# A change to a kernel

A Trainium2 kernel in raw Bass. Each change is traced through the code before it is run; then its result is given, and at the end why.

## The inputs

From the reference program:

~~~python
D_MODEL = 1024
BATCH = 1
SEQ = 256
DEPTH = 2
N_A_LAYERS = DEPTH // 2
N_B_LAYERS = DEPTH - N_A_LAYERS
RMS_EPS = 1e-6
RET_HEADS = D_MODEL // 256
RET_QK_DIM = D_MODEL // RET_HEADS
RET_V_DIM = 2 * D_MODEL // RET_HEADS
RET_IN_WIDTH = 6 * D_MODEL
RET_CHUNK = 128
RET_ROT_BASE = 10000.0
GN_EPS = 1e-6
ATT_HEADS = 16
ATT_HEAD_DIM = D_MODEL // ATT_HEADS
DIL_GROUPS = ((128, 1), (512, 4), (2048, 16))
N_GROUPS = 3
ATT_BLOCK = 128
ROPE_THETA = 500000.0
ROPE_DIMS = ATT_HEAD_DIM // 4
Q_WIDTH = N_GROUPS * ATT_HEADS * ATT_HEAD_DIM
D_FF = 2816
CONV_WIDTH = 3
MEM_LEN = 256
EPS = 1e-6
GLA_HEADS = 4
GLA_DV = 96
GLA_DK = 48
GLA_QK = GLA_HEADS * GLA_DK
GLA_WIDTH = GLA_HEADS * GLA_DV
GLA_GATE_RANK = 16
GLA_TAU = 16.0
GLA_CHUNK = 64
CONV_WIDTH_2 = 256
CONV_K = 3
MLA_HEADS = 6
MLA_NOPE = 64
MLA_ROPE = 32
MLA_V = 64
MLA_Q_RANK = 256
MLA_KV_RANK = 256
MLA_WIDTH = MLA_HEADS * MLA_V
ROPE_BASE = 10000.0
Q_BLOCK = 128
D_MIX = GLA_WIDTH + CONV_WIDTH_2 + MLA_WIDTH
def setup_inputs(seed=0):
    out = dict(first_inputs(seed))
    for name, value in second_inputs(seed + 1).items():
        if name != "x":
            out[name + "_2"] = value
    return out
def setup_inputs(seed=0):
    import zlib
    import numpy as np
    out = dict(_drawn_inputs(seed))
    spreads = {}
    factors = {'kv_norm': 3.264,
     'norm_ffn_post': 2.89,
     'ffn_conv_b': 2.833,
     'norm_mix_2': 4.492,
     'gla_b_gate_2': 44.078,
     'gla_norm_2': 64.0,
     'mla_q_norm_2': 8.0,
     'mla_kv_norm_2': 8.0,
     'norm_xattn_2': 29.041,
     'norm_mem_2': 27.652,
     'norm_final_2': 7.945}
    for name, (base, spread) in spreads.items():
        noise = np.random.default_rng([zlib.crc32(name.encode()), seed]).standard_normal(out[name].shape)
        drawn = base * np.exp(spread * noise) if base else spread * noise
        out[name] = __import__('jax').numpy.asarray(drawn.astype(out[name].dtype))
    for name, factor in factors.items():
        out[name] = (out[name] * factor).astype(out[name].dtype)
    return out
~~~

## The kernel

This version passes the check below. Parts that the changes do not touch are left out, as marked.

~~~python
from contextlib import ExitStack
import numpy as np
import concourse.bass as bass
from concourse import mybir
ALU = mybir.AluOpType
ACT = mybir.ActivationFunctionType
F32 = mybir.dt.float32
F32R = mybir.dt.float32r
I32 = mybir.dt.int32
AX_X = mybir.AxisListType.X
P = 128
SEQ = 256
NT = SEQ // P
D = 1024
KD = D // P
DEPTH = 2
RET_HEADS, RET_QK, RET_V = 4, 256, 512
RET_KT = RET_HEADS * RET_V // P
ATT_HEADS, ATT_HD, GROUPS = 16, 64, ((128, 1), (512, 4), (2048, 16))
# ... lines 20 to 30 stand in the diff
FF_TILES = D_FF // P
UPS = FF_TILES // 2
ROPE_AT, MEM_AT = 4, UPS - 3
MEM_LEN = 256
GLA_H, GLA_DK, GLA_DV, GLA_C, GLA_RANK, GLA_TAU = 4, 48, 96, 64, 16, 16.0
# ... lines 36 to 40 left out
MQK = NOPE + MROPE
# ... lines 42 to 49 left out
NEG = -1.0e30
SPLITS = (GQK, GQK, GV, GLA_RANK, GV, CONV, CONV, CONV, CONV, RANK, RANK, MROPE, MLA_W)
CUT = np.cumsum((0,) + SPLITS)
# ... lines 53 to 57 left out
def weight_blocks():
    r = np.arange
    blocks = []
# ... lines 61 to 65 left out
    def ffn(layer):
        for i in range(FF_TILES):
            cols = np.concatenate([r(P) + i * P + half * D_FF for half in range(2)])
            blocks.append(("block", "ffn_w_up", layer, cols, r(KD)))
            if i % 2 and i > 1:
                blocks.append(("out", "ffn_w_down", layer, r(D), r(2) + i - 3))
        blocks.append(("out", "ffn_w_down", layer, r(D), r(2) + 2 * (UPS - 1)))
# ... lines 73 to 81 stand in the diff
    part = lambda *ps: np.concatenate([r(CUT[p], CUT[p + 1]) for p in ps])
    pairs = lambda p, q: np.concatenate([r(P) + CUT[s] + u * P for u in range(2) for s in (p, q)])
    mem = r(MEM_H * MEM_HD)
    for l in range(DEPTH):
        blocks.append(("block", "mem_wk_2", l, mem, r(KD)))
        for cols in (part(9, 10), part(0, 1, 3), part(2)):
            blocks.append(("block", "w_in_2", l, cols, r(KD)))
# ... lines 89 to 92 left out
        for cols in (part(11, 12), part(4), pairs(5, 7), pairs(6, 8)):
# ... lines 94 to 101 left out
    chunks, starts, at = [], [], 0
    for kind, name, layer, cols, ks in weight_blocks():
# ... lines 104 to 109 left out
COLS = {}
# ... lines 111 to 115 left out
    COLS[_name] = _at
    _at += _n
NCOLS = _at
def shape_tables():
# ... lines 120 to 122 left out
    ident = np.eye(P, dtype=f)
    log_gamma = np.log(f(1.0) - f(2.0) ** (f(-5.0) - np.arange(RET_HEADS, dtype=f))).astype(f)
    diff = (np.arange(SEQ)[None, :] - tok[:, None]).astype(f)
    decay = [np.where(diff >= 0, np.exp(np.maximum(diff, 0) * g), 0).astype(f) * f(RET_QK ** -0.5) for g in log_gamma]
    inv = (f(1.0) / (f(10000.0) ** np.linspace(0.0, 1.0, RET_QK // 2, dtype=f))).astype(f)
# ... lines 128 to 141 stand in the diff
        t = np.concatenate([t, t], axis=1).astype(f)[place].reshape(NT, P, 1, ROPE_DIMS)
        return np.broadcast_to(t, (NT, P, ITEMS, ROPE_DIMS)).transpose(1, 0, 2, 3).reshape(P, -1)
    dil = np.concatenate(masks + [by_token(np.cos(ang)), by_token(np.sin(ang))], axis=1)
    causal = [np.where((tok[:, None] + qt * P) >= np.arange((qt + 1) * P)[None, :], f(0), f(NEG)).astype(f) for qt in range(NT)]
    same = (tok[:, None] // GLA_C) == (tok[None, :] // GLA_C)
    upto = (same & (tok[:, None] <= tok[None, :])).astype(f)
    after = (same & (tok[:, None] > tok[None, :])).astype(f)
# ... lines 149 to 151 left out
def hybrid_stack(nc, x_in, wstream, cols_d, rows_in, gate_in, mem_in, pos_in, ident_d, ret_in, dil_in, sec_in, out):
    chunks, starts, _ = chunk_plan()
# ... lines 154 to 156 left out
    with ctx:
        def sb(name, shape, dt=F32):
            return ctx.enter_context(nc.sbuf_tensor(name, shape, dt))
        def sem(name):
            return ctx.enter_context(nc.semaphore(name))
# ... lines 162 to 167 left out
        ahi, alo = ahl[:, :, 0, :], ahl[:, :, 1, :]
        bhi = sb("bhi", [P, 2 * KD, SEQ], F32R)
        blo = sb("blo", [P, 2 * KD, SEQ], F32R)
        ident = sb("ident", [P, P])
        cols = sb("cols", [P, NCOLS])
# ... lines 173 to 190 left out
        x_sq, x_rstd, ph_rstd = stat[:, 78:80], stat[:, 80:82], stat[:, 82:84]
# ... lines 192 to 196 left out
        pair = ctx.enter_context(nc.psum_tensor("pair", [P, 2, 2, 512], F32))
        bank = ctx.enter_context(nc.psum_tensor("bank", [P, 4, 512], F32))
# ... lines 199 to 224 left out
        d_v = [cut(1536 + i * 768, NT, PW) for i in range(2)]
        d_t = cut(3072, ITEMS, SEQ)
        d_p = [cut(4608 + i * NT * DIL_W, NT * DIL_W) for i in range(2)]
        d_pt = [cut(6912 + i * NT * DIL_W, NT * DIL_W) for i in range(2)]
# ... lines 229 to 231 left out
        d_mask = tables[:, 0:NT * DIL_W]
# ... lines 233 to 257 left out
        upto, after = tables[:, 384:512], tables[:, 512:640]
# ... lines 259 to 280 left out
        drained_a = [sem(f"drained_by_act{i}") for i in range(2)]
# ... lines 282 to 290 left out
        dve_step, act_step = sem("dve_step"), sem("act_step")
# ... lines 292 to 299 left out
        max_ready, exp_done, p_turned = sem("max_ready"), sem("exp_done"), sem("p_turned")
        pt_act, pt_dve = sem("pt_by_act"), sem("pt_by_dve")
# ... lines 302 to 311 left out
        q_hi, q_lo = sem("q_hi"), sem("q_lo")
        o_split = sem("o_split")
# ... lines 314 to 324 left out
            def at(self, what):
                return self.n.get(what, 0)
            def next_block(self, reader):
                p = self.block % 2
                before = dict(self.by[p])
                self.block += 1
                self.by[p][reader] += 1
                return p, self.by[p][reader], before
        def part_count(c, at):
            return sum(len(ps) - 1 for ps in FIRST_PARTS[:c]) + FIRST_PARTS[c].index(at) + 1
# ... lines 335 to 338 left out
        post_scratch = cut(10000, NT, D)
        LAST = ATT_HEADS - 1
# ... lines 341 to 346 stand in the diff
            return 0 if h == MEM_H - 1 else 3
        def mix_base(l):
            return RET_HEADS + (l + 1) * MLA_H + l * MEM_H
        block = ctx.enter_context(nc.Block())
        @block.sync
        def _(sp):
            sp.dma_start(ident[:, :], ident_d).then_inc(ident_in, 16)
# ... lines 354 to 356 left out
            for c, cuts in enumerate(FIRST_PARTS):
                src = wstream[starts[c]:starts[c] + P * width[c]].rearrange("(p n) -> p n", p=P)
                for a, b in zip(cuts, cuts[1:]):
                    sp.dma_start(raw[:, c, a:b], src[:, a:b]).then_inc(w_landed[c] if b == CW else part_in[n], 16)
                    n += 1
            def load(c, ahead=0, offset=0):
                if c >= RAW:
                    sp.wait_ge(lo_ready, ahead + (c - RAW + 1))
                src = wstream[bass.ds(offset + starts[c], P * width[c])].rearrange("(p n) -> p n", p=P)
                sp.dma_start(raw[:, c % RAW, 0:width[c]], src).then_inc(w_landed[c % RAW], 16)
            for c in range(len(FIRST_PARTS), RAW):
                load(c)
            sp.dma_start(cols[:, DEPTH * KD:], cols_d[:, DEPTH * KD:]).then_inc(cols_in_sem, 16)
# ... lines 370 to 390 left out
        def _(pool):
# ... lines 392 to 465 left out
            for l in range(DEPTH):
# ... lines 467 to 473 left out
                for f in range(2):
                    pool.tensor_scalar(c_o[:, f, :], c_u[:, f, :], cols[:, cw + f * 3 + 2:cw + f * 3 + 3], None, ALU.mult).then_inc(conv_pool, 1)
# ... lines 476 to 497 left out
        def _(pe):
            w = Walk()
            def product(out_ap, lhi, llo, rhi, rlo, first, last):
                pe.matmul(out_ap, lhi, rhi, start=first, stop=False, skip_group_check=True)
                pe.matmul(out_ap, lhi, rlo, start=False, stop=False, skip_group_check=True)
                return pe.matmul(out_ap, llo, rhi, start=False, stop=last, skip_group_check=True)
            def begin_block(reader):
                p, _, before = w.next_block(reader)
                if before["a"]:
                    pe.wait_ge(drained_a[p], before["a"])
                if before["v"]:
                    pe.wait_ge(drained_v[p], before["v"])
# ... lines 510 to 518 stand in the diff
                    c = w.chunk
                    pe.wait_ge(lo_ready, c + 1)
                    slot = c % RING
                    for step, s in (("high", 0), ("high", 1), ("low", 0), ("high", 2), ("low", 1), ("high", 3), ("low", 2), ("low", 3)):
                        k = 4 * half + s
                        (high_row if step == "high" else low_row)(k)
                        sl = slice(s * wd, (s + 1) * wd)
                        for t in range(NT):
                            o = pair[:, p, t, 0:wd]
                            if step == "high":
                                pe.matmul(o, tile(bhi[:, k, :], t), whi[:, slot, sl], start=k == 0, stop=False, skip_group_check=True)
                                pe.matmul(o, tile(bhi[:, k, :], t), wlo[:, slot, sl], start=False, stop=False, skip_group_check=True)
                            else:
                                mm = pe.matmul(o, tile(blo[:, k, :], t), whi[:, slot, sl], start=False, stop=k == KD - 1, skip_group_check=True)
                        if step == "high" and k == 1:
                            last_turned()
                    mm.then_inc(chunk_used, 1)
                    w.chunk += 1
            def tokens(reader, hi, lo, k0=0, lhs_ready=None, between=(), tile=in_order):
                p = begin_block(reader)
                name, layer, cs, ks = chunks[w.chunk]
                wd = len(cs)
                left = (KD if len(ks) == 4 else len(ks))
                k = 0
                between = list(between)
                while k < left:
                    c = w.chunk
                    pe.wait_ge(lo_ready, c + 1)
                    slot = c % RING
                    for s in range(len(ks)):
                        if lhs_ready is not None and s % 2 == 0:
                            lhs_ready(k, k + 2)
                        sl = slice(s * wd, (s + 1) * wd)
                        for t in range(NT):
                            mm = product(pair[:, p, t, 0:wd], tile(hi[:, k0 + k, :], t), tile(lo[:, k0 + k, :], t),
                                         whi[:, slot, sl], wlo[:, slot, sl], k == 0, k == left - 1)
                        k += 1
                        if s == len(ks) - 1:
                            mm.then_inc(chunk_used, 1)
                        if s % 2 and between:
                            between.pop(0)()
                    w.chunk += 1
            def features(reader, hi, lo, k0=0, lhs_ready=None, between=()):
                p = begin_block(reader)
                between = list(between)
# ... lines 564 to 597 left out
            def up_tile(held=None, between=(), merged=True):
                p = begin_block("v")
                between = list(between)
# ... lines 601 to 668 left out
            def summed_in_pairs(second_free=None):
                into, sums_read[:] = [], []
                for t in range(NT):
                    if t and second_free is not None:
                        p, _, earlier = w.next_block("v")
# ... lines 674 to 757 left out
            def spread_rows():
                pe.wait_ge(x_rstd_ready, w.up("x_rstd", NT))
                for t in range(NT):
                    mm = pe.matmul(bank[:, 0, t * P:(t + 1) * P], x_rstd[:, t:t + 1].to_broadcast([P, P]), ident[:, :], start=True, stop=True)
                mm.then_inc(rstd_spread, 1)
                w.up("spread")
# ... lines 764 to 774 stand in the diff
            for _ in range(WARM_UP):
                pe.matmul(bank[:, 0, 0:P], xn[:, 0, 0:P], xn[:, 0, 0:P], start=True, stop=True)
# ... lines 777 to 790 left out
            def ret_mix(h):
                pe.wait_ge(masked, 2 * (h + 1))
                pe.wait_ge(drained_a[r_vpair[h][0]], r_vpair[h][1])
# ... lines 794 to 826 left out
            def ffn(l):
                held = []
# ... lines 829 to 844 left out
            def dil_turn(b):
                pe.wait_ge(roped, 4 * (b + 1))
                if b:
                    pe.wait_ge(pt_act, 2 * b)
                    pe.wait_ge(pt_dve, 2 * b)
                for r in range(3):
                    for i in range(2):
                        src, tile = (d_k, 2 * r + i) if 2 * r + i < 3 else (d_q, 2 * r + i - 3)
                        for t in range(NT):
# ... lines 854 to 861 stand in the diff
                if h == 0:
                    pe.wait_ge(qk_out, 3 * (b + 1))
                elif n < LAST:
                    pe.wait_ge(pt_act, n)
                    pe.wait_ge(pt_dve, n)
# ... lines 867 to 885 stand in the diff
                pe.wait_ge(pt_dve, 2 * (b + 1))
                pe.wait_ge(drained_a[d_vpair[b][0]], d_vpair[b][1])
# ... lines 888 to 901 stand in the diff
            pe.wait_ge(post_ready, 2 + 4)
            held = []
            turn_rows(added, (0, 2, 0), aside, held)
            d_vpair = {}
            for b in range(PAIRS):
# ... lines 907 to 914 left out
                    at[9] = lambda c=c: dil_scores(c, 1)
                if b >= 2:
                    at[0] = lambda c=b - 2: dil_pturn(c, 1)
# ... lines 918 to 932 stand in the diff
            steps = [lambda: dil_pturn(c - 1, 1), lambda: (dil_mix(c - 1), dil_turn(c)), lambda: (dil_scores(c, 0), dil_scores(c, 1)),
                     nothing]
            for i in range(2):
                pe.wait_ge(o_split, 2 * (i + 1))
                to_model(bhi, blo, (KD + 2 * i, KD + 2 * i + 1), i == 0, False, into, steps[2 * i:2 * i + 2],
# ... lines 938 to 946 left out
            pe.wait_ge(o_split, 6)
# ... lines 948 to 954 left out
            pe.wait_ge(o_split, 7)
# ... lines 956 to 960 left out
            pe.wait_ge(o_split, 8)
# ... lines 962 to 972 left out
            for l in range(DEPTH):
# ... lines 974 to 1006 left out
                def gla_sums():
# ... lines 1008 to 1011 left out
                    for h in range(GLA_H):
                        for i, c in enumerate((1, 2)):
                            rows = slice((c % 2) * GLA_C, (c % 2 + 1) * GLA_C)
# ... lines 1015 to 1235 left out
        def _(act):
# ... lines 1237 to 1241 left out
            def first_hi(c, i):
# ... lines 1243 to 1246 left out
                if b == CW:
                    act.wait_ge(part_hi, part_count(c, a))
                    act.activation(warm, half[:, 0:1], ACT.Copy).then_inc(hi_ready, 1)
            def split_hi(c):
                while split[0] <= min(c + RING, NCH - 1):
# ... lines 1252 to 1255 left out
                    act.activation(whi[:, n % RING, 0:width[n]], raw[:, n % RAW, 0:width[n]], ACT.Copy).then_inc(hi_ready, 1)
# ... lines 1257 to 1275 left out
            def post_squares(in_pairs=False):
# ... lines 1277 to 1279 left out
                for t, sums in enumerate((first, last)):
                    for nb in range(2):
                        if t and nb:
                            act.wait_ge(chunk_used, w.chunk)
                        else:
# ... lines 1285 to 1303 stand in the diff
                if scale is None:
                    ins = act.activation(dst, pair[:, p, :, 0:wd], func)
                else:
                    for t in range(NT):
                        ins = act.activation(dst[:, t, :], pair[:, p, t, 0:wd], func, scale=scale[:, t:t + 1])
                ins.then_inc(drained_a[p], 1)
            def spread_row(squared=False):
                act.wait_ge(rstd_spread, w.up("spread"))
                if squared:
                    act.activation(rstd_sq, bank[:, 0, 0:SEQ], ACT.Square).then_inc(act_step, 1)
                act.activation(rstd_row[:, :], bank[:, 0, 0:SEQ], ACT.Copy).then_inc(spread_out, 1)
            def x_scale_ready():
                act.wait_ge(x_rstd_ready, w.up("x_rstd", NT))
# ... lines 1317 to 1331 left out
            def ret_out(h):
                k0 = 4 * h
# ... lines 1334 to 1362 left out
            def mem_out(l, half):
                p, n, _ = w.next_block("v")
# ... lines 1365 to 1378 left out
            def ffn(l):
# ... lines 1380 to 1386 left out
                for i in range(FF_TILES):
                    j = i // 2
                    passed()
                    p, n, _ = w.next_block("v")
# ... lines 1391 to 1396 left out
                    elif i < FF_TILES - 1:
                        at = fc + i * 4
                        act.wait_ge(gate_scaled, w.up("gate"))
                        act.activation(f_conv[i % 2], f_gate[i % 2], ACT.Identity,
                                       bias=cols[:, at + 3:at + 4], scale=cols[:, at + 2:at + 3]).then_inc(conv_base, 1)
# ... lines 1402 to 1427 left out
                        mem_out(0, 1)
                        catch_up()
# ... lines 1430 to 1441 stand in the diff
            row_squares(added)
            def qk_copy(b):
                for r in range(3):
                    act.wait_ge(qk_turned, 3 * b + r + 1)
                    act.activation(d_t[:, 2 * r:2 * r + 2, :], bank[:, r, :], ACT.Copy).then_inc(qk_out, 1)
            def dil_exp(b, h):
# ... lines 1448 to 1450 left out
                for qt, sl in enumerate((slice(0, DIL_W), slice(DIL_W, 2 * DIL_W))):
                    act.activation(d_p[n % 2][:, sl], d_p[n % 2][:, sl], ACT.Exp, bias=shift[:, qt:qt + 1],
                                   scale=ATT_HD ** -0.5, accum_out=total[:, qt:qt + 1]).then_inc(exp_done, 1)
            def dil_pt(b, h):
# ... lines 1455 to 1460 stand in the diff
                    dil_pt(b - 2, 1)
                used(1)
# ... lines 1463 to 1465 left out
                if b == 0:
                    used(1)
                    act.wait_ge(rstd_spread, w.up("spread"))
                    act.activation(ph_rstd, bank[:, 0, 0:NT], ACT.Copy).then_inc(spread_out, 1)
                    act.wait_ge(spread_out, w.at("spread"))
                read_block(d_k, PW, scale=ph_rstd)
                if b:
                    dil_exp(c, 0)
# ... lines 1474 to 1480 stand in the diff
                if b:
                    dil_exp(c, 1)
                passed()
                read_block(d_q, PW, scale=ph_rstd)
# ... lines 1485 to 1499 left out
            def summed(t):
                if t == 1:
                    w.chunk += 1
                p, n, _ = w.next_block("v")
                act.wait_ge(drained_v[p], n)
            for l in range(DEPTH):
# ... lines 1506 to 1511 left out
                p, n, _ = w.next_block("a")
                act.activation(e_kT.rearrange("p (a b) m -> p a (b m)", a=2), pair[:, p, :, :], ACT.Copy).then_inc(drained_a[p], 1)
# ... lines 1514 to 1519 left out
                p, n, _ = w.next_block("v")
# ... lines 1521 to 1552 left out
                p, n, _ = w.next_block("a")
# ... lines 1554 to 1577 left out
                p, n, _ = w.next_block("a")
# ... lines 1579 to 1638 left out
                p, n, _ = w.next_block("v")
# ... lines 1640 to 1653 left out
                p, n, _ = w.next_block("a")
                act.activation(e_v[:, :, 0:2 * MEM_HD], pair[:, p, :, 0:2 * MEM_HD], ACT.Copy).then_inc(drained_a[p], 1)
                catch_up()
                p, n, _ = w.next_block("a")
# ... lines 1658 to 1690 left out
                p, n, _ = w.next_block("a")
# ... lines 1692 to 1706 left out
            act.activation(post_scratch[:, 0, :], x[:, 0, :], ACT.Square, scale=D ** -0.5, accum_out=x_sq[:, 0:1]).then_inc(x_ssq, 1)
            act.wait_ge(x_half, 4 * 3 + 2 * DEPTH)
            act.activation(post_scratch[:, 1, 0:D // 2], x[:, 1, 0:D // 2], ACT.Square, scale=D ** -0.5, accum_out=sq_sum[:, 0:1]).then_inc(x_ssq, 1)
            summed(1)
            act.activation(post_scratch[:, 1, D // 2:D], x[:, 1, D // 2:D], ACT.Square, scale=D ** -0.5, accum_out=sq_sum[:, 1:2]).then_inc(x_ssq, 1)
            act.wait_ge(gained, 1)
            act.wait_ge(x_rstd_ready, w.up("x_rstd", NT))
            act.activation(xn[:, 1, 0:D // 2], xn[:, 1, 0:D // 2], ACT.Copy, scale=x_rstd[:, 1:2]).then_inc(scaled, 1)
# ... lines 1715 to 1717 left out
        def _(dve):
            w = Walk()
            split = [len(FIRST_PARTS)]
            def split_lo(c):
                while split[0] <= min(c + RING, NCH - 1):
                    n = split[0]
                    dve.wait_ge(hi_ready, n + 1)
                    dve.tensor_tensor(wlo[:, n % RING, 0:width[n]], raw[:, n % RAW, 0:width[n]],
                                      whi[:, n % RING, 0:width[n]].bitcast(F32), ALU.subtract).then_inc(lo_ready, 1)
# ... lines 1727 to 1735 left out
            def catch_up():
                split_lo(w.chunk - 1)
# ... lines 1738 to 1759 stand in the diff
                gains = gain_row[:, :].rearrange("p (n c) -> p n c", n=2)
                xg = xn[:, :, :].rearrange("p t (n c) -> p t n c", n=2)
                sums, done = [], []
                for t in range(NT):
                    if in_pairs:
                        p, n, _ = w.next_block("v")
                        sums.append(pair[:, p, :, :])
                        done.append((drained_v[p], n))
# ... lines 1768 to 1778 left out
                dve.wait_ge(gain_in, 16 * w.up("gain"))
# ... lines 1780 to 1795 left out
            def add_product():
                xh = x[:, :, :].rearrange("p t (n c) -> p t n c", n=2)
                p, n, _ = w.next_block("v")
                dve.wait_ge(half_summed, w.up("half", 2))
                dve.tensor_tensor(xh[:, 0, :, :], xh[:, 0, :, :], pair[:, p, :, :], ALU.add).then_inc(drained_v[p], 1)
                p, n, _ = w.next_block("v")
# ... lines 1802 to 1809 left out
            def mem_out(l, half):
                p, n, _ = w.next_block("v")
# ... lines 1812 to 1844 left out
            def rotate(h):
                p, n, _ = w.next_block("v")
# ... lines 1847 to 1886 left out
            for h in range(RET_HEADS):
# ... lines 1888 to 1904 left out
                p, n, _ = w.next_block("a")
# ... lines 1906 to 1937 left out
            def ffn(l):
# ... lines 1939 to 1944 left out
                for i in range(FF_TILES):
                    passed()
                    p, n, _ = w.next_block("v")
# ... lines 1948 to 1967 left out
                    dve.scalar_tensor_tensor(cv[:, 2:SEQ], gate[:, 0:SEQ - 2], cols[:, at:at + 1], cv[:, 2:SEQ], ALU.mult, ALU.add).then_inc(conv_done, 1)
# ... lines 1969 to 1986 left out
                    elif i % 2 and i > 1:
                        used(1)
# ... lines 1989 to 2000 stand in the diff
                dve.tensor_tensor(d_rc, v[:, :, 0:ROPE_DIMS], dcos, ALU.mult).then_inc(dve_step, 1)
                dve.tensor_tensor(d_rs, v[:, :, 0:ROPE_DIMS], dsin, ALU.mult).then_inc(dve_step, 1)
                dve.wait_ge(dve_step, w.up("step", 2))
                h = ROPE_DIMS // 2
                dve.tensor_tensor(v[:, :, 0:h], d_rc[:, :, 0:h], d_rs[:, :, h:2 * h], ALU.subtract).then_inc(roped, 1)
                dve.tensor_tensor(v[:, :, h:2 * h], d_rc[:, :, h:2 * h], d_rs[:, :, 0:h], ALU.add).then_inc(roped, 1)
            top, top_neg = mx, nmx
            def softmax_max(src, mask, dst, parts, scale, n, prior, own=None):
                mx, nmx = own or (top, top_neg)
                dve.wait_ge(scored, RET_HEADS + n + 1)
                if n and own is None:
                    dve.wait_ge(exp_done, 2 * n)
                if prior:
                    dve.wait_ge(p_turned, prior)
                for more, qt, s, m in parts:
                    if more and qt == 0:
                        dve.wait_ge(dve_step, w.at("step"))
                    dve.tensor_tensor_reduce(dst[:, m], src[:, s], mask[:, m], 1.0, mx[:, qt:qt + 1] if more else -3.0e38,
                                             ALU.add, ALU.max, mx[:, qt:qt + 1]).then_inc(dve_step, 1)
                    w.up("step")
                dve.wait_ge(dve_step, w.at("step"))
# ... lines 2022 to 2036 stand in the diff
                if n:
                    dve.wait_ge(p_weighed, 2 * n)
                step(dve.reciprocal(rden, last_den if n == LAST else den))
                for t in range(NT):
                    sl = slice(t * DIL_W, (t + 1) * DIL_W)
                    dve.tensor_scalar(d_p[n % 2][:, sl], d_p[n % 2][:, sl], rden[:, t:t + 1], None, ALU.mult).then_inc(p_weighed, 1)
# ... lines 2043 to 2053 stand in the diff
                    dil_pt(b - 2, 1)
                used(1)
                used(1)
                p, n, _ = w.next_block("a")
# ... lines 2058 to 2074 left out
                p, n, _ = w.next_block("a")
# ... lines 2076 to 2094 left out
            for l in range(DEPTH):
# ... lines 2096 to 2105 left out
                p, n, _ = w.next_block("v")
# ... lines 2107 to 2141 left out
                p, n, _ = w.next_block("v")
# ... lines 2143 to 2359 left out
def kernel(**inputs):
# ... lines 2361 to 2365 left out
    for (name, layer, cs, ks), at in zip(chunks, starts):
# ... lines 2367 to 2374 left out
    cols = np.concatenate([tile(a["norm_mix_pre"]), tile(a["kv_norm"]), tile(a["norm_ffn_pre"]), tile(a["ret_gn_gain"]),
                           tile(a["norm_mix_2"]), tile(a["norm_xattn_2"]), tile(a["norm_mem_2"]), tile(gla),
                           tile(a["mla_q_norm_2"]), tile(a["mla_kv_norm_2"]), ff, cw], axis=1)
    post, ffp = a["norm_mix_post"], a["norm_ffn_post"]
    rows = np.stack([post[0], ffp[0], post[1], ffp[1], a["norm_final_2"]])
    gate = np.concatenate([a["gla_w_gate_2"], a["gla_b_gate_2"][:, None, :]], axis=1).transpose(1, 0, 2).reshape(GLA_RANK + 1, -1)
    ident, ret, dil, sec = shape_tables()
# ... lines 2382 to 2385 left out
    args = [nc.dram_tensor(k, v.shape, mybir.dt.from_np(v.dtype), kind="ExternalInput").ap() for k, v in arrays.items()]
    args.append(nc.dram_tensor("out_d", (SEQ, D), F32, kind="ExternalOutput").ap())
# ... lines 2388 to 2390 left out
~~~

## The check

Each version is built for the chip and then run in the instruction-level simulator with its race detector on. The run must end, and the outputs must be finite and agree with the reference within bounds. A version can fail by a data race, a semaphore race, a deadlock, NaN or inf, wrong values, a read of memory that it has not written, or a refusal by the build. The simulator fills memory that was never written with NaN and refuses most reads of bytes that still belong to an earlier tile.

## Change 1, to the kernel above

~~~diff
--- before.py
+++ after.py
@@ -20,11 +20,12 @@
 NG = len(GROUPS)
 ROPE_DIMS = ATT_HD // 4
 PAIRS = ATT_HEADS // 2
-ORDER = (0, 2, 1)
 PLACES = ((0, 0), (0, 1), (1, 1), (0, 2), (1, 2), (1, 0))
-assert all(d == 1 or d % NT == 0 for w, d in GROUPS)
-DIL_KEYS = tuple(SEQ if d == 1 else P for w, d in GROUPS)
-DIL_W = sum(DIL_KEYS)
+CLASSES = 2 * NT
+CLS = SEQ // CLASSES
+assert all(d == 1 or d % CLASSES == 0 for w, d in GROUPS)
+DIL_W = SEQ + 2 * CLS
+V_PLACES = tuple((h, g) for g in range(NG) for h in range(2))
 PW = 2 * NG * ATT_HD
 ITEMS = 2 * NG
 D_FF = 2816
@@ -73,9 +74,10 @@
     ffn(0)
     gw = ATT_HEADS * ATT_HD
     for b in range(PAIRS):
-        cols = np.concatenate([r(ATT_HD) + g * gw + (2 * b + h) * ATT_HD for h, g in PLACES])
+        at = lambda places: np.concatenate([r(ATT_HD) + g * gw + (2 * b + h) * ATT_HD for h, g in places])
+        cols = at(PLACES)
         blocks.append(("block", "att_w_kv", None, cols, r(KD)))
-        blocks.append(("block", "att_w_kv", None, cols + NG * gw, r(KD)))
+        blocks.append(("block", "att_w_kv", None, at(V_PLACES) + NG * gw, r(KD)))
         blocks.append(("block", "att_w_q", 0, cols, r(KD)))
     blocks.append(("out", "att_w_o", 0, r(D), r(KD)))
     ffn(1)
@@ -128,14 +130,17 @@
     ang = (n.astype(f)[None, :] * inv[:, None]).astype(f).astype(np.float64)
     cos, sin = np.cos(ang).astype(f), np.sin(ang).astype(f)
     ret = np.concatenate(decay + [cos, cos, sin, sin], axis=1)
-    place = np.concatenate([n[t::NT] for t in range(NT)])
+    classes = [[n[2 * t + c::CLASSES] for c in range(2)] for t in range(NT)]
+    place = np.concatenate([keys for halves in classes for keys in halves])
+    def mask(g, queries, keys):
+        window, dil = GROUPS[g]
+        dist = queries[:, None] - keys[None, :]
+        return np.where((dist >= 0) & (dist % dil == 0) & (dist <= window), f(0), f(NEG)).astype(f)
     masks = []
     for qt in range(NT):
-        for g in ORDER:
-            window, dil = GROUPS[g]
-            keys = place if DIL_KEYS[g] == SEQ else place[qt * P:(qt + 1) * P]
-            dist = place[qt * P:(qt + 1) * P, None] - keys[None, :]
-            masks.append(np.where((dist >= 0) & (dist % dil == 0) & (dist <= window), f(0), f(NEG)).astype(f))
+        masks.append(mask(0, place[qt * P:(qt + 1) * P], place))
+        masks.append(np.concatenate([np.concatenate([mask(g, own, own) for g in ((1, 2), (2, 1))[c]], axis=1)
+                                     for c, own in enumerate(classes[qt])], axis=0))
     inv = (f(500000.0) ** (-np.arange(0, ROPE_DIMS, 2, dtype=f) / f(ROPE_DIMS))).astype(f)
     ang = (n.astype(f)[:, None] * inv[None, :]).astype(f).astype(np.float64)
     def by_token(t):
@@ -341,6 +346,10 @@
         def dil_banks(n):
             b = 2 if n == LAST else 0
             return bank[:, b:b + 2, :].rearrange("p a b -> p (a b)")
+        def in_place(rows):
+            return rows.rearrange("p (r j) -> p r j", r=CLASSES)
+        def by_class(rows):
+            return rows.rearrange("p (j r) -> p r j", r=CLASSES)
         def mixed_bank(b):
             return bank[:, 0 if b == PAIRS - 1 else 3, 0:SEQ]
         def mix_bank(h):
@@ -510,9 +519,7 @@
                 return p
             def in_order(rows, t):
                 return rows[:, t * P:(t + 1) * P]
-            def by_phase(rows, t):
-                return rows.rearrange("p (j t) -> p j t", t=NT)[:, :, t]
-            def first_tokens(reader, last_turned, tile):
+            def first_tokens(reader, last_turned, tile=in_order):
                 p = begin_block(reader)
                 wd = len(chunks[w.chunk][2])
                 for half in range(2):
@@ -764,11 +771,13 @@
             def spread_phases():
                 pe.wait_ge(q_lo, 2)
                 pe.wait_ge(x_rstd_ready, w.up("x_rstd", NT))
-                phase = ident[:, :].rearrange("p (j t) -> p j t", t=NT)
+                of_class = ident[:, :].rearrange("p (j r) -> p j r", r=CLASSES)
                 for t in range(NT):
-                    rows = slice(t * P // NT, (t + 1) * P // NT)
-                    for f in range(NT):
-                        mm = pe.matmul(bank[rows, 0, f:f + 1], phase[:, :, f], x_rstd[:, t:t + 1], start=True, stop=True)
+                    for c in range(2):
+                        for part in range(NT):
+                            rows = slice(c * CLS + part * CLS // NT, c * CLS + (part + 1) * CLS // NT)
+                            mm = pe.matmul(bank[rows, 0, t:t + 1], of_class[:, :, 2 * t + c], x_rstd[:, part:part + 1], start=True, stop=True,
+                                           tile_position=(0, rows.start))
                 mm.then_inc(rstd_spread, 1)
                 w.up("spread")
             pe.wait_ge(seeded, 1)
@@ -854,8 +863,6 @@
                             mm = pe.transpose(bank[:, r, (i * NT + t) * P:(i * NT + t + 1) * P],
                                               src[:, t, tile * P:(tile + 1) * P], ident[:, :])
                     mm.then_inc(qk_turned, 1)
-            def spot(g, qt):
-                return qt * SEQ + (0, 512 + P, 512)[g]
             def dil_scores(b, h):
                 n = 2 * b + h
                 flat = dil_banks(n)
@@ -867,19 +874,25 @@
                 else:
                     pe.wait_ge(o_split, b)
                 for qt in range(NT):
-                    for g in range(NG):
-                        i = PLACES.index((h, g))
-                        rows = slice((i % 2) * ATT_HD, (i % 2 + 1) * ATT_HD)
-                        nk = DIL_KEYS[g]
-                        k0 = 0 if nk == SEQ else qt * P
-                        mm = pe.matmul(flat[:, spot(g, qt):spot(g, qt) + nk], d_t[rows, 3 + i // 2, qt * P:(qt + 1) * P],
-                                       d_t[rows, i // 2, k0:k0 + nk], start=True, stop=True)
+                    i = PLACES.index((h, 0))
+                    rows = slice((i % 2) * ATT_HD, (i % 2 + 1) * ATT_HD)
+                    pe.matmul(flat[:, qt * 512:qt * 512 + SEQ], d_t[rows, 3 + i // 2, qt * P:(qt + 1) * P], d_t[rows, i // 2, :],
+                              start=True, stop=True)
+                    for side in range(2):
+                        for c in range(2):
+                            i = PLACES.index((h, ((1, 2), (2, 1))[c][side]))
+                            rows = slice((i % 2) * ATT_HD, (i % 2 + 1) * ATT_HD)
+                            own = slice(qt * P + c * CLS, qt * P + (c + 1) * CLS)
+                            at = qt * 512 + SEQ + side * CLS
+                            mm = pe.matmul(flat[c * CLS:(c + 1) * CLS, at:at + CLS], d_t[rows, 3 + i // 2, own], d_t[rows, i // 2, own],
+                                           start=True, stop=True)
                 mm.then_inc(scored, 1)
             def dil_pturn(b, h):
                 n = 2 * b + h
                 pe.wait_ge(p_weighed, 2 * (n + 1))
-                for s in range(0, NT * DIL_W, P):
-                    mm = pe.transpose(dil_banks(n)[:, s:s + P], d_p[n % 2][:, s:s + P], ident[:, :])
+                for qt in range(NT):
+                    for s in range(0, DIL_W, P):
+                        mm = pe.transpose(dil_banks(n)[:, qt * 512 + s:qt * 512 + s + P], d_p[n % 2][:, qt * DIL_W + s:qt * DIL_W + s + P], ident[:, :])
                 mm.then_inc(p_turned, 1)
             def dil_mix(b):
                 pe.wait_ge(pt_act, 2 * (b + 1))
@@ -888,14 +901,19 @@
                 if b and b < PAIRS - 1:
                     pe.wait_ge(o_split, b)
                 v = d_v[b % 2]
-                todo = [(0, kt, kt, range(NT)) for kt in range(NT)] + [(g, NT + a, qt, (qt,)) for a, g in enumerate(ORDER[1:]) for qt in range(NT)]
-                for a, (g, at, kt, qts) in enumerate(todo):
+                out_t = [mixed_bank(b)[h * ATT_HD:(h + 1) * ATT_HD, :] for h in range(2)]
+                pt = [d_pt[h].rearrange("p (q c) -> p q c", q=NT) for h in range(2)]
+                for kt in range(NT):
                     for h in range(2):
-                        i = PLACES.index((h, g))
-                        pt = d_pt[h].rearrange("p (q c) -> p q c", q=NT)[:, qts[0]:qts[-1] + 1, at * P:(at + 1) * P]
-                        out_t = mixed_bank(b)[h * ATT_HD:(h + 1) * ATT_HD, qts[0] * P:(qts[-1] + 1) * P].rearrange("p (q c) -> p q c", c=P)
-                        mm = pe.matmul(out_t, v[:, kt, i * ATT_HD:(i + 1) * ATT_HD], pt, start=a == 0, stop=a == len(todo) - 1,
-                                       skip_group_check=True)
+                        pe.matmul(out_t[h].rearrange("p (q c) -> p q c", q=NT), v[:, kt, h * ATT_HD:(h + 1) * ATT_HD],
+                                  pt[h][:, :, kt * P:(kt + 1) * P], start=kt == 0, stop=False, skip_group_check=True)
+                for qt in range(NT):
+                    for c in range(2):
+                        for h in range(2):
+                            item = slice(P + c * P + h * ATT_HD, P + c * P + (h + 1) * ATT_HD)
+                            own = slice(qt * P + c * CLS, qt * P + (c + 1) * CLS)
+                            mm = pe.matmul(out_t[h][:, own], v[:, qt, item], pt[h][:, qt, SEQ + c * CLS:SEQ + (c + 1) * CLS], start=False,
+                                           stop=(qt, c) == (NT - 1, 1), skip_group_check=True)
                 mm.then_inc(pair_mixed, 1)
             aside = next_pair()
             keep_warm(aside, 18)
@@ -918,15 +936,15 @@
                     at[2] = lambda c=b - 2: (dil_mix(c), dil_turn(c + 1))
                 steps = [at[i] for i in range(12)]
                 if b == 0:
-                    first_tokens("a", held[0], by_phase)
+                    first_tokens("a", held[0])
                 else:
-                    tokens("a", bhi, blo, between=steps[0:4], tile=by_phase)
-                tokens("a", bhi, blo, between=steps[4:8], tile=by_phase)
+                    tokens("a", bhi, blo, between=steps[0:4])
+                tokens("a", bhi, blo, between=steps[4:8])
                 p = (w.block - 1) % 2
                 d_vpair[b] = (p, w.by[p]["a"])
                 if b == 0:
                     pe.wait_ge(q_lo, KD)
-                tokens("a", ahi, alo, between=steps[8:12], tile=by_phase)
+                tokens("a", ahi, alo, between=steps[8:12])
             c = PAIRS - 1
             second_free = []
             into = summed_in_pairs(second_free)
@@ -1285,19 +1303,21 @@
                             act.wait_ge(half_summed, w.up("half"))
                         i = 2 * t + nb
                         act.activation(scratch[:, t, nb, :], sums[:, nb, :], ACT.Square, accum_out=sq_sum[:, i:i + 1]).then_inc(ssq_ready, 1)
-            def turn_out(dst, tiles, gain, src=None, each=False):
+            def turn_out(dst, tiles, gain, src=None, each=False, classes=False):
                 g = w.up("turn") - 1
                 act.wait_ge(turned, g + 1)
                 for i, k in enumerate(tiles):
                     for hi, gcol in zip(dst, gain):
-                        mm = act.activation(hi[0][:, hi[1] + k, :], src[:, i * SEQ:(i + 1) * SEQ], ACT.Copy,
-                                            scale=1.0 if gcol is None else cols[:, gcol + k:gcol + k + 1])
+                        o, rows = hi[0][:, hi[1] + k, :], src[:, i * SEQ:(i + 1) * SEQ]
+                        if classes:
+                            o, rows = in_place(o), by_class(rows)
+                        mm = act.activation(o, rows, ACT.Copy, scale=1.0 if gcol is None else cols[:, gcol + k:gcol + k + 1])
                     if each and i == 0:
                         mm.then_inc(row_hi, 1)
                 mm.then_inc(turned_hi, 1)
-            def rows_out(dst, gain, each=False):
+            def rows_out(dst, gain, each=False, classes=False):
                 for g in range(KD // 2):
-                    turn_out(dst, (2 * g, 2 * g + 1), gain, bank[:, g, :], each)
+                    turn_out(dst, (2 * g, 2 * g + 1), gain, bank[:, g, :], each, classes)
             def read_block(dst, cs=None, func=ACT.Copy, scale=None):
                 p, n, _ = w.next_block("a")
                 wd = 512 if cs is None else cs
@@ -1430,12 +1450,12 @@
                 post_squares()
             ffn(0)
             w.up("x_rstd", NT)
-            rows_out([(bhi, 0)], [COLS["kv_norm"]], True)
+            rows_out([(bhi, 0)], [COLS["kv_norm"]], True, True)
             catch_up()
             for k in range(KD):
                 if k % 2 == 0:
                     act.wait_ge(turned_lo, w.at("turn") - KD // 2 + k // 2 + 1)
-                ins = act.activation(ahi[:, k, :], bank[:, k // 2, (k % 2) * SEQ:(k % 2 + 1) * SEQ], ACT.Copy,
+                ins = act.activation(in_place(ahi[:, k, :]), by_class(bank[:, k // 2, (k % 2) * SEQ:(k % 2 + 1) * SEQ]), ACT.Copy,
                                scale=cols[:, COLS["norm_mix_pre"] + KD + k:COLS["norm_mix_pre"] + KD + k + 1])
                 if k % 2:
                     ins.then_inc(q_hi, 1)
@@ -1455,6 +1475,17 @@
                 n = 2 * b + h
                 act.wait_ge(p_turned, n + 1)
                 act.activation(d_pt[n % 2][:, 0:DIL_W], dil_banks(n)[:, 0:DIL_W], ACT.Copy).then_inc(pt_act, 1)
+            def read_values(v):
+                p, n, _ = w.next_block("a")
+                low, high = slice(0, CLS), slice(CLS, P)
+                for t in range(NT):
+                    act.activation(v[low, t, 0:2 * P], pair[low, p, t, 0:2 * P], ACT.Copy, scale=ph_rstd[low, t:t + 1]).then_inc(act_step, 1)
+                    act.activation(v[high, t, :].rearrange("p (a d) -> p a d", a=3)[:, 0:3:2, :],
+                                   pair[high, p, t, 0:2 * P].rearrange("p (a d) -> p a d", a=2), ACT.Copy,
+                                   scale=ph_rstd[high, t:t + 1]).then_inc(act_step, 1)
+                    act.activation(v[high, t, P:2 * P], pair[low, p, t, 2 * P:3 * P], ACT.Copy, scale=ph_rstd[low, t:t + 1]).then_inc(act_step, 1)
+                    ins = act.activation(v[low, t, 2 * P:3 * P], pair[high, p, t, 2 * P:3 * P], ACT.Copy, scale=ph_rstd[high, t:t + 1])
+                    ins.then_inc(drained_a[p] if t == NT - 1 else act_step, 1)
             for b in range(PAIRS):
                 c = b - 1
                 if b >= 2:
@@ -1474,7 +1505,7 @@
                 used(2 if b else 1)
                 if b >= 2:
                     act.wait_ge(pair_mixed, b - 1)
-                read_block(d_v[b % 2], PW, scale=ph_rstd)
+                read_values(d_v[b % 2])
                 if b:
                     dil_pt(c, 0)
                 used(1)
@@ -1738,22 +1769,24 @@
             def step(ins):
                 ins.then_inc(dve_step, 1)
                 dve.wait_ge(dve_step, w.up("step"))
-            def low_half(lo, src, hi, gcol):
+            def low_half(lo, src, hi, gcol, classes=False):
+                if classes:
+                    lo, src, hi = in_place(lo), by_class(src), in_place(hi)
                 if gcol is None:
                     return dve.tensor_tensor(lo, src, hi.bitcast(F32), ALU.subtract)
                 return dve.scalar_tensor_tensor(lo, src, cols[:, gcol:gcol + 1], hi.bitcast(F32), ALU.mult, ALU.subtract)
-            def turn_out(dst, tiles, gain, src, each=False):
+            def turn_out(dst, tiles, gain, src, each=False, classes=False):
                 dve.wait_ge(turned_hi, w.up("turn"))
                 for i, k in enumerate(tiles):
                     for (hi, lo, k0), gcol in zip(dst, gain):
                         ins = low_half(lo[:, k0 + k, :], src[:, i * SEQ:(i + 1) * SEQ], hi[:, k0 + k, :],
-                                       None if gcol is None else gcol + k)
+                                       None if gcol is None else gcol + k, classes)
                     if each and i == 0:
                         ins.then_inc(row_lo, 1)
                 ins.then_inc(turned_lo, 1)
-            def rows_out(dst, gain, each=False):
+            def rows_out(dst, gain, each=False, classes=False):
                 for g in range(KD // 2):
-                    turn_out(dst, (2 * g, 2 * g + 1), gain, bank[:, g, :], each)
+                    turn_out(dst, (2 * g, 2 * g + 1), gain, bank[:, g, :], each, classes)
             def add_post(in_pairs=False):
                 w.chunk += 1
                 w.up("half", 3)
@@ -1989,12 +2022,12 @@
                 add_post()
             ffn(0)
             w.up("spread")
-            rows_out([(bhi, blo, 0)], [COLS["kv_norm"]], True)
+            rows_out([(bhi, blo, 0)], [COLS["kv_norm"]], True, True)
             catch_up()
             for k in range(KD):
                 dve.wait_ge(q_hi, k // 2 + 1)
                 low_half(alo[:, k, :], bank[:, k // 2, (k % 2) * SEQ:(k % 2 + 1) * SEQ], ahi[:, k, :],
-                         COLS["norm_mix_pre"] + KD + k).then_inc(q_lo, 1)
+                         COLS["norm_mix_pre"] + KD + k, True).then_inc(q_lo, 1)
             def rope(buf, p, n):
                 v = buf.rearrange("p t (i d) -> p (t i) d", d=ATT_HD)
                 dve.wait_ge(drained_a[p], n)
@@ -2022,15 +2055,14 @@
                 dve.tensor_scalar(nmx, mx, -scale, None, ALU.mult).then_inc(max_ready, 1)
             def dil_max(b, h):
                 n = 2 * b + h
-                softmax_max(dil_banks(n), d_mask, d_p[n % 2], ((False, 0, slice(0, SEQ), slice(0, SEQ)), (False, 1, slice(SEQ, 512), slice(512, 512 + SEQ)),
-                             (True, 0, slice(512, 512 + SEQ), slice(SEQ, 512)), (True, 1, slice(512 + SEQ, 1024), slice(512 + SEQ, 1024))),
+                softmax_max(dil_banks(n), d_mask, d_p[n % 2], ((False, 0, slice(0, DIL_W), slice(0, DIL_W)), (False, 1, slice(512, 512 + DIL_W), slice(DIL_W, 2 * DIL_W))),
                             ATT_HD ** -0.5, n, n - 1 if n >= 2 else 0, (last_mx, last_nmx) if n == LAST else None)
             def dil_pt(b, h):
                 n = 2 * b + h
                 dve.wait_ge(p_turned, n + 1)
                 if n >= 2:
                     dve.wait_ge(pair_mixed, b)
-                dve.tensor_copy(d_pt[n % 2][:, DIL_W:2 * DIL_W], dil_banks(n)[:, DIL_W:2 * DIL_W]).then_inc(pt_dve, 1)
+                dve.tensor_copy(d_pt[n % 2][:, DIL_W:2 * DIL_W], dil_banks(n)[:, 512:512 + DIL_W]).then_inc(pt_dve, 1)
             def dil_weigh(b, h):
                 n = 2 * b + h
                 dve.wait_ge(exp_done, 2 * (n + 1))
@@ -2043,11 +2075,10 @@
             dve.wait_ge(tables_in, 16)
             def dil_osplit(b):
                 dve.wait_ge(pair_mixed, b + 1)
-                place = lambda rows: rows.rearrange("p (j t) -> p t j", t=NT)
-                src = mixed_bank(b).rearrange("p (t j) -> p t j", t=NT)
-                dve.tensor_copy(place(bhi[:, KD + b, :]), src).then_inc(dve_step, 1)
+                src = in_place(mixed_bank(b))
+                dve.tensor_copy(by_class(bhi[:, KD + b, :]), src).then_inc(dve_step, 1)
                 dve.wait_ge(dve_step, w.up("step"))
-                dve.tensor_tensor(place(blo[:, KD + b, :]), src, place(bhi[:, KD + b, :].bitcast(F32)), ALU.subtract).then_inc(o_split, 1)
+                dve.tensor_tensor(by_class(blo[:, KD + b, :]), src, by_class(bhi[:, KD + b, :].bitcast(F32)), ALU.subtract).then_inc(o_split, 1)
             for b in range(PAIRS):
                 c = b - 1
                 if b >= 2:
~~~

### Trace

1. Hunks in order.
   - Constants: `CLASSES`=4, `CLS`=64, `DIL_W` 512 to 384, `V_PLACES` added, `ORDER` and `DIL_KEYS` dropped.
   - `weight_blocks`: value columns follow `V_PLACES`.
   - `shape_tables`: `place` and the masks by class.
   - `in_place`, `by_class`: new views.
   - `by_phase` dropped; `first_tokens` defaults to `in_order`.
   - `spread_phases`: 32-row matmuls into `bank[rows, 0, t]` with `tile_position`.
   - `spot` dropped.
   - `dil_scores`: bank `qt` now holds all groups; new 64-row outputs.
   - `dil_pturn`, `dil_mix`: new offsets; merged contraction over groups 1 and 2.
   - Token calls lose `tile=by_phase`.
   - ACT and DVE `turn_out`, `rows_out`, `low_half`: class views.
   - `read_values` replaces one `read_block`; it increments `act_step` and `drained_a`.
   - `dil_max`, `dil_pt`, `dil_osplit`: new slices.

2. Sizes. `d_v` takes 2*384=768 at 1536 and 2304, unchanged. `d_p` takes 768 at 4608 and 5376, ending at 6144. `d_pt` takes 768 at 6912 and 7680, ending at 8448. `d_p` and `d_pt` shrink inside their old spans. The mask is 2*(256+64+64)=768 columns, and `d_mask` is `NT * DIL_W`=768. The definitions of `dcos` and `dsin` are left out. The space closes.

3. Is the token order consistent? `place` concatenates `n[0::4], n[1::4], n[2::4], n[3::4]`. `by_class` maps position r*64+j to source 4j+r, and `in_place` writes r*64+j. Row tile t=1 therefore holds classes 2 and 3. `bhi`, `blo`, `ahi` and `alo` all use this order, and the RoPE tables index by `place`. `dil_osplit` reads `in_place(mixed_bank(b))` and writes `by_class(...)`, which restores token order. This closes.

4. `spread_phases`: t=0, c=0, part=0 writes rows 0..32; t=1, c=1, part=1 writes rows 96..128 using `of_class[:, :, 3]`, which picks tokens 128+4j+3. Their class positions are 32+j, so row 64+32+j is right. Each matmul has `start=True` and a one-column output; the Trainium skill's PSUM page says `first_mm` clears bits, not data, so column 0 survives column 1. All use K=128, so there is one row tile. The position (0, 96) agrees with an output at partition 96. This closes.

5. Values. `read_values` reads `pair` with low rows = class 2t and high rows = class 2t+1; columns 0:128 are group 0, 128:256 group 1, 256:384 group 2. Low 0:256 copies straight. High sends group 0 to 0:128 and group 1 to 256:384. Group 2 of the low class goes to high 128:256, and group 2 of the high class to low 256:384. Item block c=0 is therefore (group 1, group 2) of class 2t, and c=1 is (group 2, group 1) of class 2t+1. These match the score order `((1, 2), (2, 1))[c]` and the mask. Every scale slice shares its input's rows. All of v is written: low 0:256 and 256:384; high 0:128, 256:384 and 128:256.

6. Are the `read_values` copies ordered? The last instruction increments `drained_a[p]`, once per block as before, on ScalarE's FIFO queue. `dil_mix` waits on `drained_a[d_vpair[b][0]]`, and reuse waits on `pair_mixed, b - 1`. Could the seven extra `act_step` increments disturb a wait? No wait on `act_step` is printed; the remaining lines are left out, so no fault rests there.

7. `dil_mix`: kt=0 starts each 64-partition half over 256 columns and kt=1 accumulates. The four class products per head then add 64 columns each with `start=False`; the bits are set there. Heads write different quadrants, and every contraction is K=128. `pt[h][:, qt, 256+c*64 ...]` has partitions 0..63 = side 0 and 64..127 = side 1, agreeing with step 5. This closes.

8. Softmax and transposes: `dil_max` reads 0:384 and 512:896, one bank each, with the reduce completed in one instruction per qt. `dil_pt` copies 0:384 on ACT and 512:896 on DVE: different banks. `dil_pturn` writes three 128-column transposes per bank. This closes.

9. `dil_scores`, n=0, h=0, qt=0. Group 0: i=`PLACES.index((0, 0))`=0, so operand rows 0:64, output `flat[:, 0:256]`, bank 0, all four quadrants. Next side 0, c=0: group 1, i=1, rows 64:128, output `flat[0:64, 256:320]`, bank 0. Then c=1: group 2, i=3, rows 64:128, `flat[64:128, 256:320]`, bank 0. Side 1 again uses rows 64:128 in bank 0 at 320:384. For h=1, group 0 is i=5 (rows 64:128) and groups 1 and 2 are i=2 and 4 (rows 0:64). At qt=1 the same happens in bank 1; at n=15 in banks 2 and 3.

10. Can the group 0 product and the group 1 product write bank 0 together? Their row tiles differ: rows 0:64 against 64:128. No wait stands between them; only `mm.then_inc(scored, 1)` follows the last. The Trainium skill's TensorE page says matmuls in distinct row groups run concurrently, starting about 4 ns apart. A 256-column stream lasts far longer. Its PSUM page says different row tiles may not access one bank at the same time, that software must keep them apart, and that two such writes into one bank and quadrant raise `PSUM_COLLISION`. Disjoint columns do not excuse it. Queue order on TensorE does not separate them.

11. Did the removed layout avoid this? `qt * SEQ + (0, 512 + P, 512)[g]` gave group 0 columns 0..512 (first bank) for both qt, and groups 1 and 2 columns 512..1024 (second bank). For h=0, rows 0:64 only reached the first bank and rows 64:128 only the second; for h=1 the reverse. Each bank met one row tile per call. Calls with successive n sharing a bank have `pt_act`/`pt_dve` or `qk_out` waits between them. The split also explains the old two-part reduce per qt. The new layout by qt loses that separation.

12. Weighing: ordering of data, values, masks and space hold on the printed lines. The standing fault is that every `dil_scores` call has two row tiles writing one bank and the same quadrants with nothing between. It arises at the first pair, before any output. The remaining doubt is whether the checker models concurrency between row tiles; if not, the values agree. The forecast is a PSUM bank conflict in `dil_scores`.

Verdict before the run: it fails with a data race (chance of passing: 30 in 100).

### Result

The version passed the check. It also gave the right result on a Trainium2 chip.

## Why change 1 passed

A near version failed with a data race:

~~~text
PsumBankConflict: PSUM bank conflict (core 0): DVE READ(bank) and the earlier Activation READ(bank) both use PSUM bank 4, partitions 0-31, and nothing orders them: the earlier instruction is Activation instruction #280 and engine DVE is only synchronized with Activation instructions through #271.
Prior Instruction I-9312 : ACT Activation wait:S[p_turned]>=1 out=[dt.float32@arena_set+6912:[[13344, 128], [1, 384]]] in=[dt.float32@bank_set:[[2048, 128], [1, 384]], 0, 1, 0] func=ActivationFunctionType.Copy  update:S[pt_by_act]++1
[cut]
~~~

From that version to this one:

~~~diff
--- before.py
+++ after.py
@@ -891,6 +891,7 @@
                 n = 2 * b + h
                 pe.wait_ge(p_weighed, 2 * (n + 1))
-                for s in range(0, NT * DIL_W, P):
-                    mm = pe.transpose(dil_banks(n)[:, s:s + P], d_p[n % 2][:, s:s + P], ident[:, :])
+                for qt in range(NT):
+                    for s in range(0, DIL_W, P):
+                        mm = pe.transpose(dil_banks(n)[:, qt * 512 + s:qt * 512 + s + P], d_p[n % 2][:, qt * DIL_W + s:qt * DIL_W + s + P], ident[:, :])
                 mm.then_inc(p_turned, 1)
             def dil_mix(b):
@@ -2062,5 +2063,5 @@
                 if n >= 2:
                     dve.wait_ge(pair_mixed, b)
-                dve.tensor_copy(d_pt[n % 2][:, DIL_W:2 * DIL_W], dil_banks(n)[:, DIL_W:2 * DIL_W]).then_inc(pt_dve, 1)
+                dve.tensor_copy(d_pt[n % 2][:, DIL_W:2 * DIL_W], dil_banks(n)[:, 512:512 + DIL_W]).then_inc(pt_dve, 1)
             def dil_weigh(b, h):
                 n = 2 * b + h
~~~

The easiest place to break was the split of the turned softmax between two engines. `DIL_W` falls from 512 to 384, so it no longer equals one PSUM bank of 512 fp32 columns.

ACT copies `dil_banks(n)[:, 0:DIL_W]` and DVE copies the other half. Both start on `p_turned` and nothing orders them against each other. The PSUM page's rule decides: two engines on one bank and quadrant collide, reads against reads included, even on disjoint columns.

The near version had DVE read `DIL_W:2 * DIL_W`, columns 384:768. Columns 384:512 lie in the bank from which ACT reads 0:384. Its message names that pair: a DVE read and an earlier Activation read of PSUM bank 4, whose ACT instruction waits on `p_turned` at 1 and increments `pt_by_act`.

This version reads `dil_banks(n)[:, 512:512 + DIL_W]`, columns 512:896, so DVE stays in the next bank. `dil_pturn` writes there with `qt * 512 + s`, 0:384 and 512:896. Before the change, `DIL_W` of 512 put the same boundary on a bank edge.

The score layout by `qt` also holds. The simulator accepted it and the chip run gave the right result.

The trace in hindsight. Step 10 went wrong. It asked "Can the group 0 product and the group 1 product write bank 0 together?" and answered with "Its PSUM page says different row tiles may not access one bank at the same time".

That is AWS's general warning. The collision measured on that page is for row tiles "of one tiling mode". The step assumed that the pair fell under it and overlapped in time.

The printed slices put the pair outside that measured case, and nothing printed shows that the two overlap. The group 0 product has 64 rows and 128 outputs; the group 1 and 2 products have 64 rows and 64 outputs. Within one head those four use one row tile: i is 1 and 3 for h=0, 2 and 4 for h=1. Within one call, only products of unequal tile shape mix row tiles in a bank. No run isolates why the chip shows no harm.

Step 12 then called this the standing fault and forecast a bank conflict from it, which the run did not report.

Step 8 reached the real risk and closed it correctly. Step 11's account of the old layout is right.

To carry over. When a width that equalled one PSUM bank shrinks, recompute which bank each engine's slice reads, since two engines' unordered reads in one bank and quadrant conflict. Before forecasting a collision between row tiles, compare the tile shapes with the case that the PSUM page measured.
